# A change to a kernel

A Trainium2 kernel in raw Bass for eight cores. Each change is traced through the code before it is run; then its result is given, and at the end why.

## The inputs

From the reference program:

~~~python
D_MODEL = 1024
BATCH = 16
SEQ = 256
DEPTH = 2
DEC_BATCH = 8
DEC_SEQ = 1024
PAST_LEN = 512
GRID_W = 64
N_EVEN = (DEPTH + 1) // 2
N_ODD = DEPTH // 2
D_MIX = D_MODEL
D_FF = 4 * D_MODEL
EPS = 1e-6
GLA_HEADS = 4
GLA_DK_HEAD = (D_MODEL // 2) // GLA_HEADS
GLA_DV_HEAD = (3 * D_MODEL // 4) // GLA_HEADS
GLA_DK = GLA_HEADS * GLA_DK_HEAD
GLA_DV = GLA_HEADS * GLA_DV_HEAD
GLA_LOWRANK = 16
GLA_TAU = 16.0
GLA_CHUNK = 64
FNET_WIDTH = D_MIX - GLA_DV
FNET_GROUPS = 4
FNET_GROUP_DIM = FNET_WIDTH // FNET_GROUPS
EV_SIZES = (GLA_DK, GLA_DK, GLA_DV, GLA_DV, GLA_LOWRANK, GLA_LOWRANK, FNET_WIDTH)
EV_IN = sum(EV_SIZES)
GMLP_WIDTH = D_MIX // 2
GMLP_GROUPS = 4
GMLP_GROUP_DIM = GMLP_WIDTH // GMLP_GROUPS
GMLP_CHUNK = 128
CONV_WIDTH = D_MIX - GMLP_WIDTH
CONV_K = 3
OD_SIZES = (2 * GMLP_WIDTH, CONV_WIDTH, CONV_WIDTH, CONV_WIDTH)
OD_IN = sum(OD_SIZES)
N_MOD = 6
kernel_name = "hybrid_diffusion_gla_fnet_gmlp_shortconv_step"
def setup_inputs(seed: int = 0) -> dict:
    key = jax.random.key(seed)
    ks = iter(jax.random.split(key, 40))
    nrm = lambda shape, s: jax.random.normal(next(ks), shape, jnp.float32) * s
    D = D_MODEL
    st_shape = (DEC_BATCH, N_EVEN, GLA_HEADS, GLA_DK_HEAD, GLA_DV_HEAD)
    return {
        "x_prompt": nrm((BATCH, SEQ, D), 1.0),
        "x_sample": nrm((DEC_BATCH, DEC_SEQ, D), 1.0),
        "state_gla_fwd": nrm(st_shape, 0.5),
        "state_gla_bwd": nrm(st_shape, 0.5),
        "c": nrm((DEC_BATCH, D), 1.0),
        "c_ctx": nrm((D,), 1.0),
        "ada_w": nrm((DEPTH, D, N_MOD * D), 0.5 * D ** -0.5),
        "ada_b": nrm((DEPTH, N_MOD * D), 0.02),
        "norm_mix_g": 1.0 + nrm((DEPTH, D), 0.02),
        "norm_ffn_g": 1.0 + nrm((DEPTH, D), 0.02),
        "ffn_w1": nrm((DEPTH, D, D_FF), D ** -0.5),
        "ffn_w2": nrm((DEPTH, D_FF, D), D_FF ** -0.5),
        "ev_w_in": nrm((N_EVEN, D, EV_IN), D ** -0.5),
        "ev_w_out": nrm((N_EVEN, D_MIX, D), D_MIX ** -0.5),
        "gla_w2_f": nrm((N_EVEN, GLA_LOWRANK, GLA_DK), GLA_LOWRANK ** -0.5),
        "gla_b2_f": nrm((N_EVEN, GLA_DK), 0.5),
        "gla_w2_b": nrm((N_EVEN, GLA_LOWRANK, GLA_DK), GLA_LOWRANK ** -0.5),
        "gla_b2_b": nrm((N_EVEN, GLA_DK), 0.5),
        "gla_norm_g": 1.0 + nrm((N_EVEN, GLA_DV_HEAD), 0.02),
        "od_w_in": nrm((N_ODD, D, OD_IN), D ** -0.5),
        "od_w_out": nrm((N_ODD, D_MIX, D), D_MIX ** -0.5),
        "gmlp_ws": nrm((N_ODD, GMLP_GROUPS, GMLP_CHUNK, GMLP_CHUNK), GMLP_CHUNK ** -0.5),
        "gmlp_b": 1.0 + nrm((N_ODD, GMLP_GROUPS, GMLP_CHUNK), 0.02),
        "conv_w": nrm((N_ODD, CONV_K, CONV_WIDTH), CONV_K ** -0.5),
        "final_norm_g": 1.0 + nrm((D,), 0.02),
    }
~~~

## The kernel

This version passes the check below. Parts that the changes do not touch are left out, as marked.

~~~python
import contextlib
import numpy as np
import concourse.bass as bass
import concourse.mybir as mybir
from concourse.bass_utils import run_bass_kernel_spmd
F32 = mybir.dt.float32
BF16 = mybir.dt.bfloat16
AF = mybir.ActivationFunctionType
ALU = mybir.AluOpType
NCORES = 8
D = 1024
NSLOT = 3
T_ALL = 1536
NMB = 3
EPS = 1e-6
MO = (2, 0, 1)
XP = (2, 0, 1)
def _consts():
# ... lines 19 to 23 left out
    s = np.arange(128)[:, None]
    t = np.arange(128)[None, :]
    cb = np.zeros((128, CB_W2), np.float32)
    cb[:, CB_ID:CB_ID + 128] = np.eye(128)
    cb[:, CB_TRI:CB_TRI + 128] = (s <= t) / 16.0
    cb[:, CB_TRI + 128:CB_TRI + 256] = (s >= t) / 16.0
    cb[:, CB_MASK:CB_MASK + 128] = (s <= t)
    cb[:, CB_MASK + 128:CB_MASK + 256] = (s >= t)
# ... lines 32 to 39 stand in the diff
        sc = 1.0 / np.sqrt(64.0 * L)
        return (np.cos(ang) * sc).astype(np.float32), (-np.sin(ang) * sc).astype(np.float32)
    p = np.arange(128)
    d = np.zeros((128, 2, 8, 512), np.float32)
    for par in range(2):
        for jj in range(4):
            cc, ss = trig(2 * (128 * jj + p) + par, np.arange(512), 1024)
# ... lines 47 to 50 left out
    for jj in range(2):
# ... lines 52 to 56 left out
CB_ID, CB_TRI, CB_MASK, CB_CS, CB_W2, CB_WST, CB_N = 0, 128, 384, 640, 896, 1920, 2432
# ... lines 58 to 64 left out
        self.at = {k: (i + 1) * step for i, k in enumerate(order or [])}
    def done(self, key):
        self.count += self.step
        if self.fixed:
            assert self.at[key] == self.count, (key, self.at[key], self.count)
        else:
            assert key not in self.at, key
            self.at[key] = self.count
        return self.sem, self.step
class Queue:
    def __init__(self, engine):
        self.engine = engine
        self.passed = {}
        self.due = None
    def wait_ge(self, event, key):
        value = event.at[key]
        if self.passed.get(event, 0) >= value:
            return
        if self.due:
            self.engine.wait_ge(*self.due)
        self.passed[event] = value
        self.due = (event.sem, value)
# ... lines 87 to 95 left out
def build():
# ... lines 97 to 125 left out
    with contextlib.ExitStack() as es:
        def sb(name, shape, dt=F32):
            return es.enter_context(nc.sbuf_tensor("sb_" + name, list(shape), dt))
        def event(name, order=None, step=1):
            return Event(nc, es, name, order, step)
# ... lines 131 to 133 left out
        A = sb("A", [128, 24576], BF16)
        B = sb("B", [128, 8256], BF16)
        hT = sb("hT", [128, 8, T_ALL], BF16)
        slots = [sb("slot%d" % i, [128, 8192], BF16) for i in range(NSLOT)]
        cb = sb("cb", [128, CB_N], BF16)
# ... lines 139 to 153 left out
        rsum = sb("rsum", [128, 7 * 16])
        psf = [es.enter_context(nc.psum_tensor("psf%d" % i, [128, 512], F32)) for i in range(8)]
        xall = X[:].bitcast(F32).rearrange("p (m c t) -> p m c t", m=NMB, c=8)
# ... lines 157 to 163 stand in the diff
            return cb[0:64, CB_W2 + d * 512 + h * 128:CB_W2 + d * 512 + (h + 1) * 128]
        def wsT(g):
            return cb[:, CB_WST + g * 128:CB_WST + (g + 1) * 128]
        def msl(m):
            return slice(m * 512, (m + 1) * 512)
        def tsl(j):
            return slice(j * 128, (j + 1) * 128)
# ... lines 171 to 184 left out
        aa, n_a = carve(A, [("sg", 9216), ("xcs", 6144), ("qe1", 3072), ("ke1", 3072), ("lr", 1536), ("eb1", 1024),
                            ("junk", 192), ("ssq", 96), ("lns", 96), ("rs", 96)])
        assert n_a <= 24576, n_a
        ba, n_b = carve(B, [("sp1", 4608), ("S", 6 * 384), ("eb2", 1024), ("ats1", 256)])
        assert n_b <= 8256, n_b
# ... lines 190 to 197 stand in the diff
        v_ = [xa["v%d" % i].rearrange("p (j n) -> p j n", j=12) for i in range(2)]
        qe = [t.rearrange("p (s b t) -> p s b t", s=6, b=2) for t in (xa["qe0"], aa["qe1"])]
        ke = [t.rearrange("p (s b t) -> p s b t", s=6, b=2) for t in (xa["ke0"], aa["ke1"])]
        spv = [t.rearrange("p (d j n) -> p d j n", d=2, j=12) for t in (xa["sp0"], ba["sp1"])]
        ktk = [xa["kt0"], xa["kt1"]]
        eb = [t.bitcast(F32) for t in (xa["eb0"], aa["eb1"], ba["eb2"])]
# ... lines 204 to 252 left out
        for k, (stage, first, each) in enumerate((
                (0, 12, 1), (0, 20, 1), (1, 8, 1), (1, 16, 1), (2, 0, 2), (2, 4, 2), (2, 8, 2), (3, 0, 2), (3, 4, 2),
                (3, 8, 2), (4, 0, 1), (4, 8, 1), (4, 16, 1), (5, 0, 1))):
            for n in range(8):
                g = first + n // each
                at = (stage, g) if stage in (2, 3, 6, 7) or g < 24 else (stage + 1, g - 24)
                SUMS_AT.setdefault(at, []).append((k, n))
        SUMS = [(k, n) for k in HALVES for n in range(8)]
# ... lines 261 to 311 left out
        LASTB = MO[2]
# ... lines 313 to 343 left out
        d_pp, d_cb, d_cbw, d_wst, d_gbs = (landing("d_" + nm, [nm]) for nm in ("pp", "cb", "cbw", "wst", "gbs"))
# ... lines 345 to 353 left out
        d_ck = [landing("d_ck%d" % c, ["ada", "rows"]) for c in range(8)]
# ... lines 355 to 357 left out
        a_sc, a_table = event("a_sc", [0]), event("a_table", [0])
        a_sq = event("a_sq", SQ0 + SQ1)
        NORMS = [(n, m, 0) for n in range(5) for m in MO] + [(4, LASTB, 1)]
# ... lines 361 to 368 stand in the diff
        a_v = event("a_v", [u[1:] for u in FILL if u[0] == "v"])
        a_ea, a_la, a_eb, a_enb = (event(nm, GS) for nm in ("a_ea", "a_la", "a_eb", "a_enb"))
        a_ss = event("a_ss", [(u, jj) for u in P2 for jj in range(2)])
        a_l2, a_rs = event("a_l2", P2), event("a_rs", P2)
        TR = [u[1] for it in range(NG + 5) for u in EARLY[it] + LATER[it] if u[0] == "tr"] + [6, 7]
        a_tr = event("a_tr", TR)
        a_gs, a_gl = event("a_gs", [u[1:] for u in DFT[:4]]), event("a_gl", range(2))
        PRE = [("lr", MO[1]), ("fin", MO[1], 0), ("fin", MO[1], 1)] + [("sg", 4 * MO[1] + k) for k in range(4)]
        partial = {u: slots[0][:, i * 1024:(i + 1) * 1024].bitcast(F32) for i, u in enumerate(PRE)}
        a_pre, v_sa = event("a_pre", PRE), event("v_sa", [u[1] for u in PRE if u[0] == "sg"])
        MORE = PRE[0:3]
        v_more = event("v_more", MORE)
        W1G = [(l, hf, b, m, oc) for l in range(2) for hf in range(2) for b in range(2) for m in MO for oc in range(8)]
        a_relu = event("a_relu", W1G)
# ... lines 383 to 389 stand in the diff
        v_pm, v_pg = event("v_pm", range(8)), event("v_pg", range(8))
# ... lines 391 to 400 stand in the diff
                              if not (SORD[G % 6] == 3 and n == 1)])
        v_msk, v_att = event("v_msk", P2), event("v_att", P2)
        v_og = event("v_og", [(u, jj) for u in P2 for jj in range(2)])
        v_gl = event("v_gl", [(c2, i) for c2 in range(2) for i in range(2)])
# ... lines 405 to 422 left out
        FIN = [(m, c, 0) for m in MO[:2] for c in range(8)] + [(LASTB, c, part) for part in range(2) for c in (range(1, 8, 2), (3, 7))[part]]
        v_y = event("v_y", FIN)
        a_xg = event("a_xg", [(c, part) for part in range(2) for c in range(8)])
        p_sp = event("p_sp", [(G, n, blk) for G in GS for n in range(2) for blk in range(2)
                              if not (n == 0 and SORD[G % 6] >= 4)])
# ... lines 428 to 435 stand in the diff
        psum = {}
        slot_end = {}
        class Banks:
# ... lines 439 to 441 left out
            def take(self, key, event_, done_key):
                bank = self.banks[self.n % len(self.banks)]
                self.n += 1
                if bank in emptied:
                    PE.wait_ge(*emptied[bank])
                emptied[bank] = (event_, done_key)
                psum[key] = psf[bank]
                return psum[key]
        emptied = {}
        main, aux = Banks(range(6)), Banks((6, 7))
# ... lines 452 to 466 left out
        def tensor_program():
            mm = nc.tensor.matmul
            def stat0(m, c):
# ... lines 470 to 473 left out
                PE(mm(psum["st", 0, m][:], onesb[:], B[:, i * 512:(i + 1) * 512], start=c == 0, stop=c == 7)).then_inc(*t_st.done((0, m, c)))
            def stat(n, m, part=0):
# ... lines 476 to 483 left out
                i.then_inc(*t_st.done((n, m, part)))
            def ada(l, b):
# ... lines 486 to 494 left out
                i.then_inc(*t_ada.done((l, b)))
# ... lines 496 to 506 left out
            def idle_matmuls(ps, n):
                PE.wait_ge(d_cb, "cb")
                for _ in range(n):
                    PE(mm(ps[:], onesb[:], cb[:, 0:512], start=True, stop=True))
            PE.wait_ge(v_set, 4)
            PE.wait_ge(a_row, 0)
            for i in range(4):
                ps = main.take(("cb", i), a_cb, i)
                PE(mm(ps[:], onesb[0:1, :], srow[:, i * 512:(i + 1) * 512], start=True, stop=True)).then_inc(*t_cb.done(i))
            for c in range(8):
                stat0(2, c)
# ... lines 518 to 532 stand in the diff
                for kc in range(4):
                    PE.wait_ge(*h_done(0, MO[1], kc))
                    i = project(u, ps, kc, kc == 0, kc == 3)
                i.then_inc(*t_pre.done(u))
            def next_three(u):
                ps = aux.take(("more", u), v_more, u)
# ... lines 539 to 544 left out
            for kc in range(8):
                for u in PRE_AHEAD.get(kc, ()):
                    first_half(u)
# ... lines 548 to 556 stand in the diff
                        i = PE(mm(ps[:, b * 2:b * 2 + 2], w[:, k, b * 128:(b + 1) * 128], scT[:, k * 2:k * 2 + 2],
# ... lines 558 to 563 stand in the diff
                PE.wait_ge(v_h, (0, 2, kc))
                for u in FIRST:
                    i = project(u, psum[u], kc, kc == 0, kc == 7)
                    if kc == 7 and u[0] == "lr":
                        i.then_inc(*t_lr.done(2))
                    elif kc == 7 and u[0] == "fin":
                        i.then_inc(*t_fin.done(u[1:]))
                    elif kc == 7:
                        i.then_inc(*t_sg.done(("a", u[1])))
# ... lines 573 to 577 left out
            def by_chunks():
                for u in CHUNKWISE:
                    (main if u in CHUNKWISE[:2] else aux).take(u, *FREED[u[0]](u))
                for kc in range(8):
                    PE.wait_ge(*h_done(0, LASTB, kc))
                    for u in CHUNKWISE:
                        i = project(u, psum[u], kc, kc == 0, kc == 7)
                        if kc == 7 and u[0] == "lr":
                            i.then_inc(*t_lr.done(LASTB))
                        elif kc == 7 and u[0] == "fin":
                            i.then_inc(*t_fin.done(u[1:]))
                        elif kc == 7:
                            i.then_inc(*t_sg.done(("a", u[1])))
            for m, unit in UNITS:
# ... lines 592 to 598 stand in the diff
                    if unit == 1:
                        by_chunks()
                    continue
                if unit == 1 and m != 2:
                    ps = main.take(("lr", m), v_lr, m)
                    for kc in half:
                        PE.wait_ge(*h_done(0, m, kc))
                        i_ = project(("lr", m), ps, kc, kc == half[0], kc == 7)
# ... lines 607 to 613 stand in the diff
                    i_.then_inc(*t_fin.done((m, c2)))
                elif 4 <= unit < 8 and 4 * m + unit - 4 not in (8, 9, 10):
                    j = 4 * m + unit - 4
                    ps = main.take(("sg", j), a_sg, ("a", j))
                    for kc in half:
# ... lines 619 to 637 stand in the diff
                    PE.wait_ge(d_gb, 1)
                    for jj in range(2):
                        for kc in range(8):
                            PE.wait_ge(*h_done(0, m, kc))
                            i_ = PE(mm(ps[:, jj * 256:(jj + 1) * 256], hT[:, kc, tsl(2 * g + jj)], wGb[kc],
                                       start=kc == 0, stop=kc == 7))
                    i_.then_inc(*t_sg.done(("b", g)))
# ... lines 645 to 677 left out
            def fill(u):
                kind = u[0]
                if kind == "q":
                    _, h, m = u
                    ps = quick.take(u, a_q, (h, m))
                    channels(ps[:], head_weight(h), 0, 128, 0, m).then_inc(*t_q.done((h, m)))
                elif kind == "k":
                    _, h, m = u
                    ps = quick.take(u, v_k, (h, m))
                    channels(ps[:], head_weight(h), 128, 128, 0, m).then_inc(*t_k.done((h, m)))
                elif kind == "v":
# ... lines 689 to 693 left out
                    i.then_inc(*t_v.done((h, g)))
                    if h == 1 and g == 2:
                        slot_end["evH01"] = (t_v, (h, g))
                elif kind == "gs":
# ... lines 698 to 707 stand in the diff
                elif kind == "gl":
                    _, c2, par = u
# ... lines 710 to 719 stand in the diff
                elif kind == "out":
                    out_projection(0, u[1], u[2], quick)
                else:
                    out_transposes(u[1])
            def out_transposes(j):
                ps = quick.take(("tr", j), a_tr, j)
# ... lines 726 to 730 left out
            def gate_logits(G):
# ... lines 732 to 738 left out
                i.then_inc(*t_a.done(G))
            def decay_sums(G):
# ... lines 741 to 747 left out
                i.then_inc(*t_b.done(G))
            def key_transposes(G):
# ... lines 750 to 757 left out
                i.then_inc(*t_tr.done(G))
            def state_products(G):
# ... lines 760 to 764 left out
                for n in range(halves):
                    for blk, (d, g) in enumerate(blocks(s)):
                        jj = n if d == 0 else 1 - n
                        PE.wait_ge(a_v, (h, g))
                        PE(mm(pss[blk][:, n * 192:(n + 1) * 192], kt[:, blk, jj, :], v_[h % 2][:, 2 * g + jj, :],
                              start=True, stop=True)).then_inc(*t_u.done((G, n, blk)))
            def scores(h, g):
# ... lines 772 to 779 left out
                i.then_inc(*t_sc.done((h, g)))
            def outputs(h, g):
                par = h % 2
                at = ats[P2.index((h, g)) % 2]
# ... lines 784 to 797 left out
                i.then_inc(*t_o.done((h, g)))
# ... lines 799 to 899 left out
        def gpsimd_program():
            dma = nc.gpsimd.dma_start
            def load(name):
                slot, n, src = W[name]
                at = in_slot[slot].index(name)
# ... lines 905 to 907 left out
            def load_half(k):
# ... lines 909 to 912 left out
                at = k % 2 * 4096
# ... lines 914 to 925 left out
            def added(n, m, c, part):
# ... lines 927 to 937 left out
                if key == last_add(n, m, part):
                    out = sum_tile(n, m)
                    at = NORMS.index((n, m, 0))
# ... lines 941 to 955 left out
            def carried_states(G):
                h, s = head_of(G)
                par = h % 2
# ... lines 959 to 1106 left out
        def scalar_program():
# ... lines 1108 to 1326 left out
            ACT.wait_ge(t_o, (3, 3))
# ... lines 1328 to 1336 left out
            for mi, m in enumerate(MO):
                for oc in range(8):
# ... lines 1339 to 1345 left out
                    if oc < 4:
                        ACT.wait_ge(t_gbc, (m, oc))
                        ACT(nc.scalar.copy(out=gbT[:, oc, msl(m)], in_=psum["gbc", m, oc][:])).then_inc(*a_gb.done((m, oc)))
            for oc in range(4):
                for m in MO:
                    ACT.wait_ge(t_gu, (oc, m))
                    act(uT[:, oc, msl(m)], psum["gu", oc, m][:], AF.Gelu_apprx_tanh).then_inc(*a_u.done((oc, m)))
# ... lines 1353 to 1361 left out
        def vector_program():
            def tt(out, a, b, op):
                return DVE(nc.vector.tensor_tensor(out=out, in0=a, in1=b, op=op))
            def stt(out, a, scalar, b, op0, op1):
                return DVE(nc.vector.scalar_tensor_tensor(out=out, in0=a, scalar=scalar, in1=b, op0=op0, op1=op1))
            def copy(out, in_):
                return DVE(nc.vector.tensor_copy(out, in_))
            def row_sum(k, n):
                i, oc, at = k // 2, 4 * (k % 2) + n // 2, SUMS.index((k, n))
# ... lines 1371 to 1373 left out
                if at >= 2:
                    DVE.wait_ge(v_sum, SUMS[at - 2])
# ... lines 1376 to 1380 left out
            def modulation(l, b):
# ... lines 1382 to 1386 left out
                else:
                    DVE.wait_ge(t_ada, (l, b))
                    raw = psum["ada", l, b][:, 0:16]
                DVE.wait_ge(d_pp, "pp")
                tt(modT[l][:, b * 8:(b + 1) * 8, :], raw.rearrange("p (c k) -> p c k", k=2),
                   pp[:, a0:a0 + 8].unsqueeze(2).to_broadcast([128, 8, 2]), ALU.add).then_inc(*v_mod.done((l, b)))
                if b in (1, 4):
# ... lines 1394 to 1396 left out
                    stt(gscT[l][:, wh, :, :], modT[l][:, b * 8:(b + 1) * 8, :], 1.0,
                        pp[:, g0:g0 + 8].unsqueeze(2).to_broadcast([128, 8, 2]), ALU.add, ALU.mult).then_inc(*v_gsc.done((l, wh)))
            def unit_rms(m, c):
                DVE.wait_ge(a_root, (0, m, 0))
                DVE.wait_ge(*x_done(m, c))
                tt(xT[m][:, c, :], xT[m][:, c, :], rstd[:], ALU.mult).then_inc(*v_xh.done((m, c)))
            def scale(n, m, c):
# ... lines 1404 to 1414 left out
                stt(ntm[c % 2][:], xT[m][:, c, :], gscT[l][:, wh, c, CI[m]:CI[m] + 1], rstd[:], ALU.mult,
                    ALU.mult).then_inc(*v_nt.done((n, m, c)))
# ... lines 1417 to 1419 left out
            DVE(nc.vector.memset(onesb[:], 1.0 / 1024)).then_inc(*v_set.done(0))
            DVE(nc.vector.memset(cst[:, 0:1], EPS)).then_inc(*v_set.done(1))
            DVE(nc.vector.memset(cst[:, 1:2], 1.0)).then_inc(*v_set.done(2))
# ... lines 1423 to 1428 stand in the diff
                    unit_rms(2, c0)
                sh_sc = modT[0][:, c:c + 9:8, :]
                DVE.wait_ge(t_ck, c)
                DVE.wait_ge(d_pp, "pp")
                tt(sh_sc, psum["ck", c][:, 0:4].rearrange("p (b k) -> p b k", b=2),
                   pp[:, PP_ADAB + c:PP_ADAB + c + 9:8].unsqueeze(2).to_broadcast([128, 2, 2]), ALU.add).then_inc(*v_pm.done(c))
                DVE.wait_ge(v_pm, c)
                DVE(nc.vector.tensor_scalar(out=gscT[0][:, 0, c, :], in0=modT[0][:, 8 + c, :], scalar1=1.0,
                                            scalar2=pp[:, PP_GMIX + c:PP_GMIX + c + 1], op0=ALU.add,
                                            op1=ALU.mult)).then_inc(*v_pg.done(c))
                DVE.wait_ge(v_pg, c)
# ... lines 1440 to 1445 stand in the diff
                    for u in MORE:
                        rows = slice(0, 32 if u[0] == "lr" else 128)
                        DVE.wait_ge(t_more, u)
                        DVE.wait_ge(a_pre, u)
                        tt(partial[u][rows, :], psum["more", u][rows, :], partial[u][rows, :], ALU.add).then_inc(*v_more.done(u))
            for m, unit in UNITS:
                if unit == 1:
                    DVE.wait_ge(t_lr, m)
                    if m == MO[1]:
                        DVE.wait_ge(v_more, ("lr", m))
                        tt(lrT[0:32, msl(m)], psum["lr", m][0:32, :], partial["lr", m][0:32, :], ALU.add).then_inc(*v_lr.done(m))
                    else:
                        copy(lrT[0:32, msl(m)], psum["lr", m][0:32, :]).then_inc(*v_lr.done(m))
# ... lines 1459 to 1481 stand in the diff
            def out_residual(l, m, oc):
                DVE.wait_ge(t_out, (l, m, oc))
# ... lines 1484 to 1496 left out
            def decayed(G):
                h, s = head_of(G)
                par = h % 2
# ... lines 1500 to 1504 left out
                tt(ke[par][:, s, :, :], qview(k_[par], s), n3, ALU.mult).then_inc(*v_ke.done(G))
                DVE.wait_ge(a_q, (h, m))
                tt(qe[par][:, s, :, :], qview(q_[par], s), e3, ALU.mult).then_inc(*v_qe.done(G))
            def key_copy(G):
                DVE.wait_ge(t_tr, G)
                if G >= 2:
                    DVE.wait_ge(t_u, (G - 2, 0 if SORD[(G - 2) % 6] == 3 else 1, 1))
                copy(ktk[G % 2], psum["kt", G][:].bitcast(BF16)[:, 0:512]).then_inc(*v_kt.done(G))
            def state_steps(G):
                h, s = head_of(G)
                k = 0 if s < 4 else s - 3
                for n in range(1 if s == 3 else 2):
                    for blk, (d, g) in enumerate(blocks(s)):
                        u = psum["u", G, blk][:, n * 192:(n + 1) * 192]
                        DVE.wait_ge(t_u, (G, 0 if s == 3 else 1, blk))
                        if s >= 4:
                            if n == 0:
                                if G:
                                    DVE.wait_ge(p_sp, ((G - 1 if s == 5 else G - 5), 1, blk))
                                copy(SC[:, d, :], u).then_inc(*v_st.done((G, n, blk)))
# ... lines 1525 to 1529 left out
                        else:
                            p = 2 * s + n
                            src, dst = SL[d][p % 3], SL[d][(p + 1) % 3]
                            if s == 0 and n == 0:
                                DVE.wait_ge(d_s0[d], h)
                                tt(dst, src, u, ALU.add).then_inc(*v_st.done((G, n, blk)))
# ... lines 1536 to 1539 left out
                            if p >= 2:
                                q = p - 2
                                Gq = h * 6 + SORD.index(q // 2)
                                DVE.wait_ge(p_sp, (Gq, q % 2, [i for i, (dd, _) in enumerate(blocks(q // 2)) if dd == d][0]))
                        dec, ready = decay(G, n, blk, d)
                        DVE.wait_ge(a_eb, ready)
                        stt(dst, src, dec, u, ALU.mult, ALU.add).then_inc(*v_st.done((G, n, blk)))
            def mask(h, g):
                i = P2.index((h, g))
                a4 = att[i % 2][:].rearrange("p (j d t) -> p j d t", j=2, d=2)
                DVE.wait_ge(t_sc, (h, g))
                tt(att[i % 2][:].rearrange("p (j n) -> p j n", j=2), psum["sc", h, g][:].rearrange("p (j n) -> p j n", j=2),
                   mask2.unsqueeze(1).to_broadcast([128, 2, 256]), ALU.mult).then_inc(*v_msk.done((h, g)))
                DVE.wait_ge(v_msk, (h, g))
                if i >= 2:
                    DVE.wait_ge(t_o, P2[i - 2])
                tt(ats[i % 2][:].rearrange("p (j t) -> p j t", j=2), a4[:, :, 0, :], a4[:, :, 1, :],
                   ALU.add).then_inc(*v_att.done((h, g)))
            def gated(h, g):
                c0 = h * 12 + 2 * g
                DVE.wait_ge(a_rs, (h, g))
                for jj in range(2):
                    o = sg[:, 2 * g + jj, h * 192:(h + 1) * 192]
                    stt(o, psum["o", h, g][:, jj * 192:(jj + 1) * 192], rs_t[:, c0 + jj:c0 + jj + 1], o, ALU.mult,
                        ALU.mult).then_inc(*v_og.done(((h, g), jj)))
            def fill(u):
                kind = u[0]
                if kind == "k":
                    _, h, m = u
                    DVE.wait_ge(t_k, (h, m))
                    copy(k_[h % 2][:, msl(m)], psum[u][:]).then_inc(*v_k.done((h, m)))
                elif kind == "gl" and u[2]:
                    c2 = u[1]
                    DVE.wait_ge(t_dft, ("gl", c2, 1))
                    DVE.wait_ge(a_gl, c2)
                    for i, op in enumerate((ALU.add, ALU.subtract)):
                        tt(hT[:, 6 + c2, msl(i)], dtmp[c2], psum["gl", c2, 1][:], op).then_inc(*v_gl.done((c2, i)))
# ... lines 1577 to 1615 left out
            def ffn(l):
                n = 2 + 2 * l
                for hf in range(2):
                    for b in range(2):
                        for mi, m in enumerate(MO):
                            for oc in range(8):
# ... lines 1622 to 1627 left out
                                tt(aT[:, b * 8 + oc, msl(m)], t, t, ALU.mult).then_inc(*v_sqr.done(key))
# ... lines 1629 to 1650 left out
            def last_block(c0, c1, part):
                cs = PARTS[part]
                DVE.wait_ge(a_root, (4, LASTB, part))
                DVE.wait_ge(a_xg, (c1, part))
                x = xT[LASTB][:, c0:c1 + 1, cs]
                tt(x, x, ntm[0][:, cs].unsqueeze(1).to_broadcast([128, c1 + 1 - c0, cs.stop - cs.start]),
                   ALU.mult).then_inc(*v_y.done((LASTB, c1, part)))
            def final(m, c, part=0):
# ... lines 1659 to 1662 left out
                stt(xT[m][:, c, cs], xT[m][:, c, cs], pp[:, PP_GFIN + c:PP_GFIN + c + 1], root_tile(4, m)[:, cs], ALU.mult,
                    ALU.mult).then_inc(*v_y.done(key))
# ... lines 1665 to 1669 left out
            for mi, m in enumerate(MO):
                for oc in range(8):
# ... lines 1672 to 1676 left out
                    if oc >= 4:
                        DVE.wait_ge(t_gbc, (m, oc))
                        copy(gcT[:, oc - 4, msl(m)], psum["gbc", m, oc][:]).then_inc(*v_gc.done((m, oc - 4)))
            def cw(oc, k):
                return pp[:, PP_CONV + oc * 3 + k:PP_CONV + oc * 3 + k + 1]
            for oc in range(4):
                z, ac = zs[oc % 2], accs[oc % 2]
                for m in MO:
                    DVE.wait_ge(t_z, (oc, m))
                    DVE.wait_ge(v_gc, (m, oc))
                    tt(z[:, msl(m)], psum["z", oc, m][:], gcT[:, oc, msl(m)], ALU.mult).then_inc(*v_z.done((oc, m)))
                DVE.wait_ge(v_z, (oc, MO[2]))
                DVE(nc.vector.tensor_scalar(out=ac, in0=z, scalar1=cw(oc, 1), scalar2=None, op0=ALU.mult)).then_inc(*v_cv.done((oc, 0)))
                i = 0
                for a, b, rw in ((0, 1024, 64), (1024, 1536, 256)):
# ... lines 1692 to 1694 left out
                    stt(a3[:, :, 1:rw], z3[:, :, 0:rw - 1], cw(oc, 0), a3[:, :, 1:rw], ALU.mult, ALU.add).then_inc(*v_cv.done((oc, i + 1)))
                    DVE.wait_ge(v_cv, (oc, i + 1))
                    stt(a3[:, :, 0:rw - 1], z3[:, :, 1:rw], cw(oc, 2), a3[:, :, 0:rw - 1], ALU.mult, ALU.add).then_inc(*v_cv.done((oc, i + 2)))
# ... lines 1698 to 1700 left out
                tt(gbT[:, oc, :], ac, gbT[:, oc, :], ALU.mult).then_inc(*v_cv.done((oc, 5)))
            def spatial(j):
# ... lines 1703 to 1705 left out
                tt(t[:], psum["gm", j][:], gbt, ALU.add).then_inc(*v_ga.done(j))
                DVE.wait_ge(a_u, (3, j // 4))
                DVE.wait_ge(v_ga, j)
                tt(hT[:, 0:4, tsl(j)], t[:].rearrange("p (g t) -> p g t", g=4), uT[:, :, tsl(j)], ALU.mult).then_inc(*v_gm.done(j))
# ... lines 1710 to 1731 left out
def _kmaj(w):
    k = w.shape[0] // 128
    return np.ascontiguousarray(w.reshape(k, 128, w.shape[1]).transpose(1, 0, 2).reshape(128, k * w.shape[1]))
def make_in_maps(inputs, consts):
# ... lines 1736 to 1749 left out
    cbw[32, 0:512] = f(inputs["gla_b2_f"])[0]
    cbw[16:32, 512:1024] = f(inputs["gla_w2_b"])[0]
    cbw[32, 512:1024] = f(inputs["gla_b2_b"])[0]
    wst = np.ascontiguousarray(f(inputs["gmlp_ws"])[0].transpose(2, 0, 1).reshape(128, 512))
    gbs = np.ascontiguousarray(np.broadcast_to(f(inputs["gmlp_b"])[0].reshape(1, 512), (128, 512)))
    ew = f(inputs["ev_w_in"])[0]
    ow = f(inputs["od_w_in"])[0]
# ... lines 1757 to 1762 stand in the diff
        adaw=np.stack([_kmaj(aw[0][:, b * 1024:(b + 1) * 1024]) for b in (2, 3, 4)]),
        adat=np.stack([np.ascontiguousarray(aw[l][:, b * 1024:(b + 1) * 1024].T.reshape(2, 4, 128, 1024).transpose(0, 2, 1, 3)).reshape(2, 128, 4096)
# ... lines 1765 to 1771 stand in the diff
                               for hf in range(2)]) for l in range(2)]),
        dft=consts["dft"],
    )
    maps = []
    for i in range(NCORES):
        cond = np.stack([c_ctx, c[i]], axis=0)
        m = dict(shared)
# ... lines 1779 to 1802 left out
~~~

## The check

Each version is built for the chip and then run in the instruction-level simulator with its race detector on. The run must end, and the outputs must be finite and agree with the reference within bounds. A version can fail by a data race, a semaphore race, a deadlock, NaN or inf, wrong values, a read of memory that it has not written, or a refusal by the build. The simulator fills memory that was never written with NaN and refuses most reads of bytes that still belong to an earlier tile.

## Change 1, to the kernel above

~~~diff
--- before.py
+++ after.py
@@ -32,8 +32,8 @@
     a = np.arange(64)
     ang = 2 * np.pi * ((a[:, None] * a[None, :]) % 64) / 64.0
     for g in range(2):
-        cb[g * 64:(g + 1) * 64, CB_CS + g * 64:CB_CS + (g + 1) * 64] = np.cos(ang)
-        cb[g * 64:(g + 1) * 64, CB_CS + 128 + g * 64:CB_CS + 128 + (g + 1) * 64] = np.sin(ang)
+        cb[g * 64:(g + 1) * 64, CB_CS + g * 64:CB_CS + g * 64 + 33] = np.cos(ang)[:, 0:33]
+        cb[g * 64:(g + 1) * 64, CB_CS + g * 64 + 33:CB_CS + (g + 1) * 64] = np.sin(ang)[:, 1:32]
     c["cbc"] = pack(cb)
     def trig(rows_, cols_, L):
         ang = 2 * np.pi * ((rows_[:, None] * cols_[None, :]) % L).astype(np.float64) / L
@@ -157,7 +157,7 @@
         xT = [xall[:, XP[m]] for m in range(NMB)]
         identb = cb[:, CB_ID:CB_ID + 128]
         mask2 = cb[:, CB_MASK:CB_MASK + 256]
-        cs64 = cb[:, CB_CS:CB_CS + 256]
+        cs64 = cb[:, CB_CS:CB_CS + 128]
         def tri(d):
             return cb[:, CB_TRI + d * 128:CB_TRI + (d + 1) * 128]
         def w2aug(d, h):
@@ -190,8 +190,11 @@
         crow = A[0:1, 0:4096].bitcast(F32)
         srow = A[0:1, 4096:6144]
         lrT = aa["lr"]
-        finT = aa["qe1"].rearrange("p (c t) -> p c t", c=2)
-        xcs = aa["xcs"].rearrange("p (j c n) -> p j c n", j=12, c=2)
+        wF = aa["qe1"][:, 0:2048].rearrange("p (k n) -> p k n", k=8)
+        xcs = aa["xcs"].rearrange("p (j k n) -> p j k n", j=12, k=2)
+        def pair_of(m, i):
+            at = 2 * m + i
+            return xcs[:, at:at + 5:4, :, :] if m < 2 else xcs[:, 2 * at:2 * at + 2, :, :]
         sg = aa["sg"].rearrange("p (j n) -> p j n", j=12)
         q_ = [xa["q0"], xa["q1"]]
         k_ = [xa["k0"], xa["k1"]]
@@ -361,8 +364,8 @@
         a_ln, a_root = event("a_ln", NORMS), event("a_root", NORMS)
         H_ACT = [(n, m, c) for n in range(4) for m in MO for c in range(8) if not (n == 0 and m == 2)]
         a_h = event("a_h", H_ACT)
-        UNITS = ([(m, unit) for m in MO[:2] for unit in range(1, 12)] + [(m, unit) for m in MO[:2] for unit in (12, 13)] +
-                 [(LASTB, unit) for unit in range(1, 14)])
+        UNITS = ([(m, unit) for m in MO[:2] for unit in range(1, 8)] + [(m, unit) for m in MO[:2] for unit in (12, 13)] +
+                 [(LASTB, unit) for unit in (*range(1, 8), 12, 13)])
         a_sg = event("a_sg", [("a", 4 * m + unit - 4) if unit < 8 else ("b", 2 * m + unit - 12) for m, unit in UNITS
                               if 4 <= unit < 8 or unit >= 12])
         a_q = event("a_q", [u[1:] for u in FILL if u[0] == "q"])
@@ -383,7 +386,7 @@
         a_gb = event("a_gb", [(m, oc) for m in MO for oc in range(4)])
         a_u = event("a_u", [(oc, m) for oc in range(4) for m in MO])
         a_v1 = event("a_v1", JORD)
-        v_set = event("v_set", range(5))
+        v_set = event("v_set", range(6))
         ADA = [(0, 2), (0, 3), (0, 4)] + LATE
         v_mod = event("v_mod", ADA)
         v_gsc = event("v_gsc", [(0, 1), (1, 0), (1, 1)])
@@ -391,10 +394,10 @@
         v_xh = event("v_xh", [(m, c) for m in MO for c in range(8)])
         v_h = event("v_h", [(0, 2, c) for c in range(8)])
         v_lr = event("v_lr", MO)
-        v_fin = event("v_fin", [(m, c2) for m in MO for c2 in range(2)])
-        def xcs_of(m):
-            return [(e * 4 + g if m < 2 else 2 * g + e) for g in (2 * m, 2 * m + 1) for e in range(2)]
-        v_xcs = event("v_xcs", [j for m in MO for j in xcs_of(m)])
+        v_wf = event("v_wf", range(8))
+        FIN_ORDER = [(m, i) for m in dict.fromkeys(u[0] for u in UNITS) for i in range(2)]
+        v_xa = event("v_xa", [(u, k) for u in FIN_ORDER for k in range(2)])
+        v_xcs = event("v_xcs", [(u, k) for u in FIN_ORDER for k in range(2)])
         v_k = event("v_k", [u[1:] for u in FILL if u[0] == "k"])
         v_ke, v_qe, v_kt = (event(nm, GS) for nm in ("v_ke", "v_qe", "v_kt"))
         v_st = event("v_st", [(G, n, blk) for G in GS for n in range(2) for blk in range(2)
@@ -428,8 +431,8 @@
         p_ac = event("p_ac", ADDS)
         p_sx = event("p_sx", [(G, blk) for G in GS if SORD[G % 6] >= 4 for blk in range(2)])
         t_ck, t_cb, t_pre, t_more = event("t_ck"), event("t_cb"), event("t_pre"), event("t_more")
-        t_st, t_ada, t_lr, t_fin, t_sg, t_xcs, t_q, t_k, t_v, t_a, t_b, t_tr, t_u, t_sc, t_o = (
-            event("t_" + nm) for nm in ("st", "ada", "lr", "fin", "sg", "xcs", "q", "k", "v", "a", "b", "tr", "u", "sc", "o"))
+        t_st, t_ada, t_lr, t_fin, t_sg, t_q, t_k, t_v, t_a, t_b, t_tr, t_u, t_sc, t_o = (
+            event("t_" + nm) for nm in ("st", "ada", "lr", "fin", "sg", "q", "k", "v", "a", "b", "tr", "u", "sc", "o"))
         t_og, t_dft, t_out, t_w1, t_w2, t_gbc, t_z, t_gu, t_gv, t_gm = (
             event("t_" + nm) for nm in ("og", "dft", "out", "w1", "w2", "gbc", "z", "gu", "gv", "gm"))
         PE, ACT, DVE, POOL, SP = (Queue(e) for e in (nc.tensor, nc.scalar, nc.vector, nc.gpsimd, nc.sync))
@@ -518,15 +521,20 @@
             wE = slots[2][:, 0:6400].rearrange("p (k n) -> p k n", k=8)
             wC, wG = wE[:, :, 0:288], wE[:, :, 288:800]
             wGb = [prod[kc // 4][:, kc % 4 * 256:(kc % 4 + 1) * 256] for kc in range(8)]
-            FIRST = [("lr", 2), ("fin", 2, 0), ("fin", 2, 1), ("sg", 8), ("sg", 9), ("sg", 10)]
-            FREED = {"lr": lambda u: (v_lr, u[1]), "fin": lambda u: (v_fin, u[1:]), "sg": lambda u: (a_sg, ("a", u[1]))}
+            FIRST = [("lr", 2), ("sg", 8), ("sg", 9), ("sg", 10), ("fin", 2, 0), ("fin", 2, 1)]
+            FREED = {"lr": lambda u: (v_lr, u[1]), "fin": lambda u: (v_xa, (u[1:], 1)), "sg": lambda u: (a_sg, ("a", u[1]))}
             for u in FIRST:
                 main.take(u, *FREED[u[0]](u))
             def project(u, ps, kc, start, stop):
                 if u[0] == "lr":
                     return PE(mm(ps[0:32, :], wC[:, kc, 0:32], hT[:, kc, msl(u[1])], start=start, stop=stop))
                 if u[0] == "fin":
-                    return PE(mm(ps[:], wC[:, kc, 32 + u[2] * 128:160 + u[2] * 128], hT[:, kc, msl(u[1])], start=start, stop=stop))
+                    at = 512 * u[1] + 256 * u[2]
+                    PE.wait_ge(v_wf, kc)
+                    for e in range(2):
+                        tok = slice(at + e, at + 256, 2) if u[1] < 2 else slice(at + 128 * e, at + 128 * e + 128)
+                        i = PE(mm(ps[:, e * 256:(e + 1) * 256], hT[:, kc, tok], wF[:, kc, :], start=start and e == 0, stop=stop and e == 1))
+                    return i
                 return PE(mm(ps[:], hT[:, kc, tsl(u[1])], wG[:, kc, :], start=start, stop=stop))
             def first_half(u):
                 ps = aux.take(("pre", u), a_pre, u)
@@ -548,9 +556,12 @@
                 if kc == 7:
                     for u in MORE:
                         next_three(u)
-                ps = aux.take(("ck", kc), v_pm, kc)
+                ps = aux.take(("ck", kc), v_wf, kc)
                 w = slots[kc // 4][:, kc % 4 * 2048:(kc % 4 + 1) * 2048].rearrange("p (k n) -> p k n", k=8)
                 PE.wait_ge(d_ck[kc], "rows")
+                PE.wait_ge(d_cb, "cb")
+                for i_ in range(2):
+                    PE(mm(ps[:, 256 + i_ * 128:384 + i_ * 128], wC[:, kc, 32 + i_ * 128:160 + i_ * 128], cs64, start=True, stop=True))
                 PE.wait_ge(a_sc, 0)
                 for b in range(2):
                     for k in range(8):
@@ -558,6 +569,7 @@
                                   start=k == 0, stop=k == 7))
                 i.then_inc(*t_ck.done(kc))
                 if kc == 1:
+                    PE.wait_ge(v_wf, kc - 1)
                     idle_matmuls(psum["ck", kc - 1], 5)
                 for u in PRE_BEHIND.get(kc, ()):
                     first_half(u)
@@ -592,7 +604,7 @@
                 half = range(8)
                 if m == MO[1]:
                     half = range(7, 8) if unit < 4 else range(4, 8)
-                if (m, unit) == (MO[1], 8):
+                if (m, unit) == (2, 12):
                     for c in range(8):
                         stat0(LASTB, c)
                 if m == LASTB and unit <= 4:
@@ -607,7 +619,7 @@
                     i_.then_inc(*t_lr.done(m))
                 elif unit in (2, 3) and m != 2:
                     c2 = unit - 2
-                    ps = main.take(("fin", m, c2), v_fin, (m, c2))
+                    ps = main.take(("fin", m, c2), *FREED["fin"](("fin", m, c2)))
                     for kc in half:
                         PE.wait_ge(*h_done(0, m, kc))
                         i_ = project(("fin", m, c2), ps, kc, kc == half[0], kc == 7)
@@ -619,19 +631,6 @@
                         PE.wait_ge(*h_done(0, m, kc))
                         i_ = project(("sg", j), ps, kc, kc == half[0], kc == 7)
                     i_.then_inc(*t_sg.done(("a", j)))
-                elif 8 <= unit < 12:
-                    j = xcs_of(m)[unit - 8]
-                    ps = main.take(("xcs", j), v_xcs, j)
-                    PE.wait_ge(v_fin, (m, 1))
-                    PE.wait_ge(d_cb, "cb")
-                    for c2 in range(2):
-                        if m < 2:
-                            e, g = j // 4, j % 4
-                            lt = finT[:, c2, 256 * g + e:256 * (g + 1):2]
-                        else:
-                            lt = finT[:, c2, tsl(j)]
-                        i_ = PE(mm(ps[:, c2 * 256:(c2 + 1) * 256], lt, cs64, start=True, stop=True))
-                    i_.then_inc(*t_xcs.done(j))
                 elif unit >= 12:
                     g = 2 * m + unit - 12
                     ps = main.take(("sgb", g), a_sg, ("b", g))
@@ -698,10 +697,10 @@
                     _, sq_, c2 = u
                     d256 = slots[2][:, 7168:8192].rearrange("p (j k n) -> p j k n", j=2, k=2)
                     ps = quick.take(u, a_gs, (sq_, c2))
-                    PE.wait_ge(v_xcs, 11)
+                    PE.wait_ge(v_xcs, ((2, 1), 1))
                     for jj in range(2):
                         for k in range(2):
-                            i = PE(mm(ps[:, 0:256], xcs[:, 8 + 2 * sq_ + jj, c2, k * 128:(k + 1) * 128], d256[:, jj, k, :],
+                            i = PE(mm(ps[:, 0:256], xcs[:, 8 + 2 * sq_ + jj, k, c2 * 128:(c2 + 1) * 128], d256[:, jj, k, :],
                                       start=jj == 0 and k == 0, stop=jj == 1 and k == 1))
                     i.then_inc(*t_dft.done(u))
                     slot_end["evH23"] = (t_dft, u)
@@ -710,10 +709,10 @@
                     dv = slots[1][:].rearrange("p (k j t) -> p k j t", k=2, j=8)
                     ps = quick.take(u, *((v_gl, (c2, 1)) if par else (a_gl, c2)))
                     PE.wait_ge(d_dft, "dft")
-                    PE.wait_ge(v_xcs, 7)
+                    PE.wait_ge(v_xcs, ((LASTB, 1), 1))
                     for jq in range(4):
                         for k in range(2):
-                            i = PE(mm(ps[:], xcs[:, par * 4 + jq, c2, k * 128:(k + 1) * 128], dv[:, k, par * 4 + jq, :],
+                            i = PE(mm(ps[:], xcs[:, par * 4 + jq, k, c2 * 128:(c2 + 1) * 128], dv[:, k, par * 4 + jq, :],
                                       start=jq == 0 and k == 0, stop=jq == 3 and k == 1))
                     i.then_inc(*t_dft.done(u))
                     slot_end["dft"] = (t_dft, u)
@@ -1423,6 +1422,7 @@
             DVE(nc.vector.memset(lrT[32:64, :], 0.0)).then_inc(*v_set.done(3))
             DVE.wait_ge(v_set, 3)
             DVE(nc.vector.memset(lrT[32:33, :], 1.0)).then_inc(*v_set.done(4))
+            DVE(nc.vector.memset(xcs[:, :, 1, :].rearrange("p j (g a b) -> p j (g a) b", a=2, b=32)[:, :, :, 0:1], 0.0)).then_inc(*v_set.done(5))
             unit_rms(2, 0)
             for c in range(8):
                 for c0 in ((1,), (2, 3, 4, 5), (6, 7), (), (), (), (), ())[c]:
@@ -1440,6 +1440,7 @@
                 DVE(nc.vector.tensor_scalar(out=hT[:, c, msl(2)], in0=xT[2][:, c, :], scalar1=gscT[0][:, 0, c, 0:1],
                                             scalar2=modT[0][:, c, 0:1], op0=ALU.mult,
                                             op1=ALU.add)).then_inc(*v_h.done((0, 2, c)))
+                copy(wF[:, c, :], psum["ck", c][:, 256:512]).then_inc(*v_wf.done(c))
                 for c0 in {2: range(4), 3: range(4, 8)}.get(c, ()):
                     unit_rms(0, c0)
                 if c == 6:
@@ -1459,23 +1460,29 @@
                 elif unit < 4:
                     u = ("fin", m, unit - 2)
                     DVE.wait_ge(t_fin, u[1:])
+                    out = pair_of(m, unit - 2).rearrange("p e k (g n) -> p e k g n", g=4)
+                    ps4 = psum[u][:].rearrange("p (e g n) -> p e g n", e=2, g=4)
                     if m == MO[1]:
                         DVE.wait_ge(v_more, u)
-                        tt(finT[:, u[2], msl(m)], psum[u][:], partial[u], ALU.add).then_inc(*v_fin.done(u[1:]))
+                        pa4 = partial[u].rearrange("p (e g n) -> p e g n", e=2, g=4)
+                        for k, (a, b) in enumerate(((0, 33), (33, 64))):
+                            tt(out[:, :, k, :, k:k + b - a], ps4[:, :, :, a:b], pa4[:, :, :, a:b], ALU.add).then_inc(*v_xa.done((u[1:], k)))
                     else:
-                        copy(finT[:, u[2], msl(m)], psum[u][:]).then_inc(*v_fin.done(u[1:]))
+                        for k, (a, b) in enumerate(((0, 33), (33, 64))):
+                            copy(out[:, :, k, :, k:k + b - a], ps4[:, :, :, a:b]).then_inc(*v_xa.done((u[1:], k)))
+                    DVE.wait_ge(v_xa, (u[1:], 1))
+                    copy(out[:, :, 0, :, 33:64], out[:, :, 0, :, 1:32]).then_inc(*v_xcs.done((u[1:], 0)))
+                    DVE.wait_ge(v_set, 5)
+                    DVE(nc.vector.tensor_scalar(out=out[:, :, 1, :, 33:64], in0=out[:, :, 1, :, 1:32], scalar1=-1.0, scalar2=None,
+                                                op0=ALU.mult)).then_inc(*v_xcs.done((u[1:], 1)))
                 elif unit < 8 and m == MO[1]:
                     u = ("sg", 4 * m + unit - 4)
                     DVE.wait_ge(t_sg, ("a", u[1]))
                     DVE.wait_ge(a_pre, u)
                     tt(psum[u][:], psum[u][:], partial[u], ALU.add).then_inc(*v_sa.done(u[1]))
-                elif 8 <= unit < 12:
-                    j = xcs_of(m)[unit - 8]
-                    DVE.wait_ge(t_xcs, j)
-                    copy(xcs[:, j, :, :], psum["xcs", j][:].rearrange("p (c n) -> p c n", c=2)).then_inc(*v_xcs.done(j))
-                    if (m, unit) == (MO[1], 11):
-                        for c in range(8):
-                            unit_rms(LASTB, c)
+                if (m, unit) == (MO[1], 7):
+                    for c in range(8):
+                        unit_rms(LASTB, c)
             def residual(key, l, b, m, oc, ps, cs=slice(0, 512)):
                 stt(xT[m][:, oc, cs], ps[:, cs], modT[l][:, b * 8 + oc, CI[m]:CI[m] + 1], xT[m][:, oc, cs], ALU.mult,
                     ALU.add).then_inc(*v_res.done(key))
@@ -1757,6 +1764,8 @@
     w1 = f(inputs["ffn_w1"]); w2 = f(inputs["ffn_w2"]); aw = f(inputs["ada_w"])
     evH = [_kmaj(np.concatenate([ew[:, h * 128:(h + 1) * 128], ew[:, 512 + h * 128:512 + (h + 1) * 128],
                                           ew[:, 1024 + h * 192:1024 + (h + 1) * 192]], axis=1)) for h in range(4)]
+    freq = np.concatenate([np.arange(33), np.arange(63, 32, -1)])
+    out_rows = np.concatenate([np.arange(768)] + [768 + g * 64 + freq for g in range(4)])
     shared = dict(
         gbs=gbs, cbc=consts["cbc"], cbw=cbw, wst=wst,
         evH01=np.concatenate(evH[0:2], axis=1), evH23=np.concatenate(evH[2:4] + [consts["dft256"]], axis=1),
@@ -1765,7 +1774,9 @@
                        for l, b in [(0, 5)] + [(1, k) for k in range(6)]]),
         adap=np.stack([_kmaj(np.concatenate([aw[0][:, b * 1024 + o * 128:b * 1024 + (o + 1) * 128] for b in range(2)], axis=1))
                        for o in range(8)]),
-        evE=np.concatenate([ew[:, 2560:2848], ew[:, 1792:2304]], axis=1).reshape(8, 128, 800), evGb=_kmaj(ew[:, 2304:2560]), evO=_kmaj(f(inputs["ev_w_out"])[0]),
+        evE=np.concatenate([ew[:, 2560:2592].reshape(8, 128, 32),
+                            ew[:, 2592:2848].reshape(8, 128, 2, 128).transpose(0, 3, 2, 1).reshape(8, 128, 256),
+                            ew[:, 1792:2304].reshape(8, 128, 512)], axis=2), evGb=_kmaj(ew[:, 2304:2560]), evO=_kmaj(f(inputs["ev_w_out"])[0][out_rows]),
         odG=_kmaj(ow[:, 1024:2048]), odH=_kmaj(ow[:, 2048:2560]), odUV=_kmaj(ow[:, 0:1024]), odO=_kmaj(f(inputs["od_w_out"])[0]),
         w1=np.stack([np.stack([_kmaj(w1[l][:, b * 1024:(b + 1) * 1024]) for b in range(4)]) for l in range(2)]),
         w2=np.stack([np.stack([np.stack([_kmaj(w2[l][hf * 2048:(hf + 1) * 2048, b * 512:(b + 1) * 512]) for b in range(2)])
~~~

### Trace

1. The diff, hunk by hunk.
- Constants: the 256 cos/sin columns at `CB_CS` shrink to 128 (33 cos and 31 sin per group of 64); `cs64` is narrowed.
- Carving: `finT` goes, `wF` takes 2048 of the 3072 columns of `qe1`; `xcs` becomes (j, k, n); `pair_of` is new.
- `UNITS` loses 8 to 11; `v_set` gets a sixth key; `v_fin` is replaced by `v_wf` and `v_xa`; `v_xcs` is re-keyed; `t_xcs` goes.
- PE: `FIRST` is reordered, `project` for fin becomes token-major, the `ck` bank also receives two products, one wait precedes the idle matmuls, `stat0(LASTB)` moves to (2,12), the xcs unit goes, and gs/gl index `xcs` anew.
- DVE: a memset of `xcs`, a copy into `wF`, the fin evacuation with mirroring, and moved `unit_rms(LASTB)`.
- Host: `evE` fin columns are transposed, `evO` rows permuted.

2. Constants and host layout. `np.cos(ang)[:, 0:33]` fills 33 columns and `np.sin(ang)[:, 1:32]` fills 31, in all 64 per group; `cs64` spans 640 to 768. `reshape(8,128,2,128).transpose(0,3,2,1)` gives row n, column i*128+p. With `wC[:, kc, 32+i*128:...]` stationary, the result on partition p is the sum over n of W[kc*128+p, i*128+n]·cs[n, col]. That is the weight row wanted by `wF[:, kc, :]`. Widths are 32+256+512 = 800, as `wE` expects. Closed.

3. PSUM of `ck`. The two new products write columns 256:384 and 384:512, each with start and stop; the old groups then write 0:4. Does a later start destroy columns 256:512? The Trainium skill's PSUM page says a first matmul clears bits, not data, and each new product is complete in one matmul. So the data stands. `t_ck` sits on the last matmul, and the TensorE page says matmuls complete in program order, so it covers the new columns. The bank is released by `v_wf`, whose copy comes after the `v_pm` read on the same DVE queue. Closed.

4. Idle matmuls. At kc=1 they overwrite `psum["ck", 0]` wholly. The old iteration 0 had waited only for `v_h (0,2,0)`, which precedes the new copy. `PE.wait_ge(v_wf, kc - 1)` waits for `v_wf 0`, the copy of columns 256:512. Can that hang? DVE c=0 needs `t_ck 0`, already issued. Closed.

5. Do the new `v_wf` waits make a cycle? In `FIRST` at kc, PE waits `v_wf kc`; DVE reaches it after `t_ck kc`, issued earlier in the same trip, and before `unit_rms(0, c0)` for c=2 and 3. `first_half` needs `v_wf` 0 to 3. `PRE_AHEAD` and `PRE_BEHIND` are left out, but the old code already needed `h_done(0, 0, 3)`. The scale of that block by chunk 3 uses `gscT` and `modT`, written under `v_pm 3` and `v_pg 3`, hence after `t_ck 3`. `v_wf 3` follows those on DVE with no further PE dependency. `next_three` runs at kc=7 and by its name needs chunks 4 to 6; `v_wf 6` stands before the `if c == 6` wait on `t_more`. Chunk 7 is awaited after `t_ck 7`. No cycle is found.

6. Accumulation of fin. One bank holds two groups, e=0 in columns 0:256 and e=1 in 256:512. At kc=0, e=0 carries `start=start and e == 0`; it clears all bits of the bank. The e=1 matmul has no start and finds clear bits, so it overwrites. From kc=1 both add. At kc=7 only e=1 carries stop. The same holds for partial runs with start at kc=4 or 7. The PSUM page names exactly this idiom for disjoint columns. Closed.

7. Token slices. For (0,0): e=0 takes 0,2,...,254 and e=1 takes 1,...,255; `pair_of` gives j=0 and 4. For (1,1): tokens 768 to 1023, j=3 and 7. For (2,1): 1280:1408 and 1408:1536, j=10 and 11. These match the old `e * 4 + g` and `2 * g + e`. Closed.

8. Evacuation. For k=0 columns 0:33 go to 0:33; for k=1 columns 33:64 go to 1:32. Mirror positions 33:64 copy 1:32, negated for sine. `freq` has 63 down to 33 there, and cosine is even and sine odd, so the signs agree. Positions 0 and 32 of sine come from the memset: (g a b) with b=32, first element of each, eight per j. Every one of the 64 positions is written. `evO` rows use the same `freq`, so the final product matches. Sine stays positive with the -sin in `trig`, as before.

9. Operand legality. The outputs have free dims e, g, n: three, which fits the `s3s3d3_tt` form cited by the Trainium skill on scalar operands. `tt` reads one PSUM and one fp32 SBUF input. bf16 starts at odd elements are element-aligned. In-place mirroring reads 1:32 and writes 33:64, without overlap. Closed.

10. Same-engine hazards. The mirror copies wait `v_xa (u, 1)`, whose count includes (u,0). The sine mirror also waits `v_set 5`, so later PE waits on `v_xcs` carry the memset too. PSUM release is on `(u[1:], 1)`, after both reads. gs waits `((2,1),1)` and gl `((LASTB,1),1)`, the twelfth of twelve keys, as `FIN_ORDER` runs m=2,0,1. Done order equals the fixed order. Closed.

11. Memory lifetime. The memset hits columns 9216:15360 of `A`; `crow` and `srow` end at 6144, inside `sg`. `wF` is written from c=0, earlier than `finT` was; lines that might alias `qe1` or `xcs` early are left out, and none printed does. `qe1` is rewritten by DVE in `decayed`, after DVE waited every `t_fin`, which covers the PE reads of `wF`.

12. Banks and the moved statistics. (0,7) is now followed directly by (2,12), so `stat0(LASTB)` holds the old place. From `FIRST` on, six consecutive takes fill six banks; sg 11 waits `v_lr 2`, lr 0 waits `a_sg` of 8, sg 0 waits `v_xa (2,0)`. Does DVE stall in `unit_rms(LASTB)` while PE needs a DVE release? The fin banks of m=0 are freed at units 2 and 3, and `v_sa` is done by unit 7, both before that stall. The `a_root` it awaits needs `stat0`, which PE reaches. The ACT side of this is left out; its printed event order still follows `UNITS`.

13. Removed names. `finT`, `xcs_of`, `v_fin` and `t_xcs` occur in no printed line that remains. `cs64` is read only by the new products, behind `d_cb`.

14. Weighing. The riskiest access is the DVE copy of `psum["ck", c][:, 256:512]` against bank reuse and idle matmuls; release by `v_wf` and `PE.wait_ge(v_wf, kc - 1)` close it. No fault follows from the printed lines. What remains is the unseen ACT program and early uses of `A`. The forecast is a pass.

Verdict before the run: it passes the check (chance of passing: 83 in 100).

### Result

The version passed the check. It also gave the right result on a Trainium2 chip.

## Why change 1 passed

A near version failed with a data race:

~~~text
PsumBankConflict: PSUM bank conflict (core 0): DVE READ(psf7) and the earlier PE WRITE(psf7) both use PSUM bank 7, partitions 0-31, and nothing orders them: the earlier instruction is PE instruction #30 and engine DVE is only synchronized with PE instructions through #28.
Prior Instruction I-78 :  PE Matmult out=[dt.float32@psf7_set+384:[[512, 128], [1, 128]]] in=[dt.bfloat16@sb_cb_set+640:[[2432, 128], [1, 128]], dt.bfloat16@sb_slot2_set+160:[[8192, 128], [1, 128]]] start_tensor_calc=True stop_tensor_calc=True tile_size=(128, 128) tile_position=(0, 0)  update:S[t_wf]++1
[cut]
~~~

From that version to this one (the hunks that bear on the fault; 2 others are left out):

~~~diff
--- before.py
+++ after.py
@@ -560,4 +560,7 @@
                 w = slots[kc // 4][:, kc % 4 * 2048:(kc % 4 + 1) * 2048].rearrange("p (k n) -> p k n", k=8)
                 PE.wait_ge(d_ck[kc], "rows")
+                PE.wait_ge(d_cb, "cb")
+                for i_ in range(2):
+                    PE(mm(ps[:, 256 + i_ * 128:384 + i_ * 128], wC[:, kc, 32 + i_ * 128:160 + i_ * 128], cs64, start=True, stop=True))
                 PE.wait_ge(a_sc, 0)
                 for b in range(2):
@@ -566,8 +569,4 @@
                                   start=k == 0, stop=k == 7))
                 i.then_inc(*t_ck.done(kc))
-                PE.wait_ge(d_cb, "cb")
-                for i_ in range(2):
-                    i = PE(mm(ps[:, 256 + i_ * 128:384 + i_ * 128], wC[:, kc, 32 + i_ * 128:160 + i_ * 128], cs64, start=True, stop=True))
-                i.then_inc(*t_wf.done(kc))
                 if kc == 1:
                     PE.wait_ge(v_wf, kc - 1)
@@ -1442,5 +1441,4 @@
                                             scalar2=modT[0][:, c, 0:1], op0=ALU.mult,
                                             op1=ALU.add)).then_inc(*v_h.done((0, 2, c)))
-                DVE.wait_ge(t_wf, c)
                 copy(wF[:, c, :], psum["ck", c][:, 256:512]).then_inc(*v_wf.done(c))
                 for c0 in {2: range(4), 3: range(4, 8)}.get(c, ()):
~~~

The place where it could most easily have broken is the bank `psum["ck", kc]`, which now holds the two `cs64` products (columns 256:512) beside the `ck` groups (columns 0:4). DVE waits for `t_ck` and then reads columns 0:4. This version issues both products before the groups, and `i.then_inc(*t_ck.done(kc))` sits on the last matmul of all. The TensorE page says matmuls complete in program order, so `t_ck` covers every write to the bank in that trip.

The near version issued the products after `t_ck` and counted them on `t_wf`, for which DVE waited only before the `wF` copy. Its message names a product: `sb_slot2_set+160` is trip 0, second product, writing `psf7_set+384`. DVE was ordered through #28, likely the matmul carrying `t_ck`, while #30 is the product. The DVE read is not printed, but it is not the `wF` copy, which waited for the `t_wf` count that this product raises; the other printed DVE read of the bank is the `tt` on columns 0:4. The columns are disjoint, but the deciding rule, stated by the message and by the PSUM page, goes by bank and quadrant.

The later overwrites wait for `v_wf`: the bank's release, and `PE.wait_ge(v_wf, kc - 1)` before the idle matmuls.

The trace in hindsight. Step 3 decided it: `t_ck` "sits on the last matmul", so it "covers the new columns". It asked whether data survive rather than whether DVE's early read meets a PE write in the bank, but the line it closed on is the one that matters. Step 5 rested on the left-out contents of `PRE_AHEAD` and `PRE_BEHIND` and took the chunks of `next_three` from its name; the printed ranges (first half 0 to 3, `range(7, 8)` later) agree with 4 to 6. Steps 11 and 12 left open early uses of `A` and the ACT side; the pass in simulation and the right result on the chip settle both for this version.

To carry over. When matmuls are added to a PSUM bank and quadrant that another engine already reads, check that what that engine waits for before the first such read implies that the last of them is complete, as a semaphore on the last of them or on a matmul issued after all of them does, or that those the wait does not cover wait for the reads, even where the columns are disjoint.
